# A change to a kernel

A Trainium2 kernel in Tile. Each change is traced through the code before it is run; then its result is given, and at the end why.

## The inputs

From the reference program:

~~~python
D_MODEL = 1024
BATCH = 1
SEQ = 256
DEPTH = 2
CHUNK = 64
Q_BLOCK = 128
HEAD_DIM = 64
A_HEADS = 4
B_HEADS = 8
C_HEADS = 8
IDX_HEADS = 4
IDX_DIM = 64
TOPK_MAX = 256
N_BRANCHES = 3
D_FF = 4 * D_MODEL
PLE_DIM = 256
ROPE_THETA = 10000.0
EPS = 1e-6
A_QK = A_HEADS * 2 * HEAD_DIM
A_V = A_HEADS * 2 * HEAD_DIM
A_WIDTH = A_V
B_WIDTH = B_HEADS * HEAD_DIM
C_WIDTH = C_HEADS * HEAD_DIM
IN_SPLITS = (A_QK, A_QK, A_V, B_WIDTH, B_WIDTH, B_WIDTH, C_WIDTH, C_WIDTH, C_WIDTH,
             IDX_HEADS * IDX_DIM, IDX_DIM, IDX_HEADS, N_BRANCHES * D_MODEL)
W_IN_COLS = (2 * A_QK + A_V + 3 * B_WIDTH + 3 * C_WIDTH + IDX_HEADS * IDX_DIM + IDX_DIM
             + IDX_HEADS + N_BRANCHES * D_MODEL)
RET_HEADS = 4
RET_DK = 128
RET_DV = 256
RET_QK = RET_HEADS * RET_DK
RET_V = RET_HEADS * RET_DV
ROPE_BASE = 10000.0
HG_HEADS = 8
HG_DK = 128
HG_DV = 128
HG_K = HG_HEADS * HG_DK
HG_V = HG_HEADS * HG_DV
HG_BLOCK = 16
SWA_HQ = 16
SWA_HKV = 4
SWA_HD = 64
SWA_WINDOW = 128
def setup_inputs(seed=0):
    out = dict(first_inputs(seed))
    for name, value in second_inputs(seed + 1).items():
        if name != "x":
            out[name + "_2"] = value
    return out
def setup_inputs(seed=0):
    import zlib
    import numpy as np
    out = dict(_drawn_inputs(seed))
    spreads = {}
    factors = {'c_q_norm': 4.73,
     'c_k_norm': 4.968,
     'ple_norm': 4.416,
     'hgrn_norm_g_2': 24.697,
     'swa_sinks_2': 31.155}
    for name, (base, spread) in spreads.items():
        noise = np.random.default_rng([zlib.crc32(name.encode()), seed]).standard_normal(out[name].shape)
        drawn = base * np.exp(spread * noise) if base else spread * noise
        out[name] = __import__('jax').numpy.asarray(drawn.astype(out[name].dtype))
    for name, factor in factors.items():
        out[name] = (out[name] * factor).astype(out[name].dtype)
    return out
~~~

## The kernel

This version passes the check below. Parts that the changes do not touch are left out, as marked.

~~~python
import math
from contextlib import contextmanager
import ml_dtypes
import numpy as np
import concourse.bass as bass
import concourse.tile as tile
from concourse import mybir
from concourse._compat import with_exitstack
F32 = mybir.dt.float32
F32R = mybir.dt.float32r
BF16 = mybir.dt.bfloat16
I32 = mybir.dt.int32
ACT = mybir.ActivationFunctionType
ALU = mybir.AluOpType
AX = mybir.AxisListType
S = 256
D = 1024
KU = 2
NEG = -1.0e30
OUT = -3.0e38
EPS = 1e-6
LN_EPS = 1e-5
ALPHA = 4.0 ** 0.25
MAGIC = 12582912.0
# ... lines 25 to 37 left out
    same = (s // 32) == (t // 32)
# ... lines 39 to 97 left out
class Ker:
    COMMON = {"raw": 5, "whi": 5, "wlo": 5, "x": 2, "aT": 6, "row": 2}
    BLOCK1 = {"s4": 14, "s2": 8}
    BLOCK2 = {"s4": 14, "s2": 8}
    MOE = {"s4": 6, "s2": 4, "raw2": 9, "hp": 6, "s1": 4}
    PSUM = {"mm": 3, "tp": 2, "at": 2, "ov": 1}
    def __init__(self, ctx, tc, I, off):
        self.tc, self.nc, self.I, self.off = tc, tc.nc, I, off
        p = lambda name, **k: ctx.enter_context(tc.tile_pool(name=name, bufs=1, **k))
        self.constp = p("constp")
        self.commonp = p("commonp")
        self.smallp = ctx.enter_context(tc.tile_pool(name="smallp", bufs=8))
        self.psump = p("psump", space=bass.MemoryType.PSUM)
        self.phasep, self.bufs = None, dict(self.COMMON)
        self.c = {}
        self.rawtags, self.nraw = ("raw",), 0
        self.behind, self.powed = None, None
        self.pending = []
    @contextmanager
    def phase(self, name, bufs):
        with self.tc.tile_pool(name=name, bufs=1) as p:
            self.phasep, self.bufs = p, {**self.COMMON, **bufs}
            yield p
        self.phasep = None
    def tl(self, tag, shape, dt=F32, name=None):
        pool = self.commonp if tag in self.COMMON else self.phasep
        return pool.tile(shape, dt, tag=tag, name=name or tag, bufs=self.bufs[tag])
    def s4(self, shape, dt=F32, name="s4"):
        return self.tl("s4", shape, dt, name)
    def s2(self, shape, dt=F32, name="s2"):
        return self.tl("s2", shape, dt, name)
    def x2d(self, name):
        return self.tl("x", [128, 2, D], name=name)
    def ps(self, tag):
        return self.psump.tile([128, 512], F32, tag=tag, name="ps_" + tag, bufs=self.PSUM[tag])
    def small(self, shape, dt=F32, name="sm"):
        return self.smallp.tile(shape, dt, tag="sm%d" % (int(np.prod(shape[1:])) // 33), name=name)
    def consts(self, g, pool, eng):
        a = self.I[g]
        t = pool.tile([128, a.shape[1]], BF16 if g[0] == "h" else F32, name="cst_" + g)
        eng.dma_start(t, a)
        for k, (gg, o, m) in self.off.items():
            if gg == g:
                self.c[k] = t[:, o:o + m]
    def setup(self):
        self.consts("c0", self.constp, self.nc.sync)
        self.consts("h0", self.constp, self.nc.gpsimd)
        self.ident = self.c["ident"]
        self.mhalf = self.constp.tile([128, 16], F32, name="mhalf")
        self.nc.gpsimd.memset(self.mhalf, -0.5)
        self.ident16 = self.c["ident16"]
        self.cmask16 = self.c["cmask16"].rearrange("p (t k) -> p t k", t=2)
    def rep(self, ap1d, name):
        t = self.tl("row", [128, D], name=name)
        self.nc.gpsimd.dma_start(t, ap1d.partition_broadcast(128))
        return t
    def later(self, steps, fn):
        self.pending.append([steps, fn])
    def tick(self, steps=1):
        for p in list(self.pending):
            p[0] -= steps
            if p[0] <= 0:
                self.pending.remove(p)
                p[1]()
    def flush(self):
        while self.pending:
            self.tick(100)
    @staticmethod
    def run(gen):
        while True:
            try:
                next(gen)
            except StopIteration as e:
                return e.value
    @staticmethod
    def need(R, *keys):
        while any(k not in R for k in keys):
            yield "blocked"
    def weave(self, R, main, fill):
        def step():
            return next(fill, "end")
        for ask in main:
            if isinstance(ask, str):
                while ask not in R:
                    assert step() not in ("blocked", "end"), ask
            else:
                for _ in range(ask or 0):
                    if step() in ("blocked", "end"):
                        break
# ... lines 187 to 192 left out
    def order(self, first, then):
        self.tc.add_manual_dep(then.ins, first.ins.name, mybir.DependencyInfo(
            mybir.DependencyClass.NoSync, mybir.DependencyReason.DATA), reason="order")
    def log_tables(self, before, after):
        load = self.nc.scalar.preload_act_table_set("natural_log_exp_and_others")
        self.order(before, load)
        self.order(load, after())
    def rsqrt(self, ss, n, scale, eps):
# ... lines 201 to 204 left out
        if n <= 2:
            self.powed = nc.gpsimd.tensor_tensor(y, v, self.mhalf[:, 0:n], op=ALU.pow)
            return y
        i1 = self.small([128, n], I32, name="ri")
# ... lines 209 to 216 left out
    def split(self, hi, lo, src, scale=None):
        nc = self.nc
        if scale is None:
            nc.scalar.copy(hi, src)
            nc.vector.tensor_sub(lo, src, hi.bitcast(F32))
        else:
            nc.scalar.activation(hi, src, ACT.Copy, scale=scale)
            nc.vector.scalar_tensor_tensor(lo, src, scale, hi.bitcast(F32), op0=ALU.mult, op1=ALU.subtract)
    def tsplit(self, hi, lo, src, kt, scale=None):
        nc = self.nc
        p = self.ps("tp")
        for k in range(kt):
            nc.tensor.transpose(p[:, k * 128:(k + 1) * 128], src[:, k * 128:(k + 1) * 128], self.ident)
        self.split(hi, lo, p[:, 0:kt * 128].rearrange("p (k t) -> p k t", k=kt), scale)
    def y_parts(self, y, name, scale=None):
        hi = self.s4([128, 4, 256], F32R, name=name + "h")
        lo = self.s4([128, 4, 256], F32R, name=name + "l")
        for t in range(2):
            tt = slice(t * 128, (t + 1) * 128)
            self.tsplit(hi[:, :, tt], lo[:, :, tt], y[:, t], 4, scale)
        return hi, lo
    def parts_get(self, parts):
        def get(k, t):
            hi, lo = parts[k // 4]
            tt = slice(t * 128, (t + 1) * 128)
            return hi[:, k % 4, tt], lo[:, k % 4, tt]
        return get
    def wload(self, w, k0, kn, c0, n):
        nc = self.nc
# ... lines 246 to 248 left out
        lo = self.tl("wlo", [128, KU, 512], F32R)
        nc.sync.dma_start(
            raw[:, 0:kn, 0:n],
            w[k0 * 128:(k0 + kn) * 128, c0:c0 + n].rearrange("(k p) n -> p k n", p=128))
        nc.scalar.copy(hi[:, 0:kn, 0:n], raw[:, 0:kn, 0:n])
        sub = nc.vector.tensor_sub(lo[:, 0:kn, 0:n], raw[:, 0:kn, 0:n], hi[:, 0:kn, 0:n].bitcast(F32))
        if self.behind is not None:
            self.order(self.behind, sub)
        return hi, lo
    def wrow(self, w, k):
        nc = self.nc
        raw = self.tl(self.rawtags[self.nraw % len(self.rawtags)], [128, 2, 512], name="raw")
        self.nraw += 1
        hi = self.tl("whi", [128, 2, 512], F32R)
        lo = self.tl("wlo", [128, 2, 512], F32R)
        nc.sync.dma_start(raw.rearrange("p a n -> p (a n)"), w[k * 128:(k + 1) * 128, :])
        nc.scalar.copy(hi, raw)
        nc.vector.tensor_sub(lo, raw, hi.bitcast(F32))
        return hi, lo
    def down(self, aT, w, ks, k_all, acc, ts=(0, 1), hold=False, evac=None):
        def products(k, hl, i, t):
            hi, lo = hl
            for cb in range(2):
                self.mm3(acc[i][cb], aT(k, t), hi[:, cb], lo[:, cb], k == 0, k == k_all - 1)
        held = []
        for k in ks:
            hl = self.wrow(w, k)
            if hold:
                held.append((k, hl))
                continue
            for i, t in enumerate(ts):
                products(k, hl, i, t)
            yield
        for i, t in enumerate(ts):
            for k, hl in held:
                products(k, hl, i, t)
            if evac is not None:
                for cb in range(2):
                    evac(t, cb, acc[i][cb])
    def dense_T(self, aT, w, kt, c0, n, tag):
        nc = self.nc
        ps = [self.ps(tag) for _ in range((n + 255) // 256)]
        for k0 in range(0, kt, KU):
            hi, lo = self.wload(w, k0, KU, c0, n)
            for k in range(k0, k0 + KU):
                ah, al = aT(k)
                for j in range(n // 128):
# ... lines 296 to 298 left out
                    nc.tensor.matmul(o, hi[:, k - k0, cj], ah, start=False, stop=False)
                    nc.tensor.matmul(o, hi[:, k - k0, cj], al, start=False, stop=(k == kt - 1 and (j % 2 == 1 or j == n // 128 - 1)))
            self.tick()
            yield
        return ps
    def mm3(self, out, a, whi, wlo, start, stop):
        nc = self.nc
        ah, al = a
        nc.tensor.matmul(out, ah, wlo, start=start, stop=False)
        nc.tensor.matmul(out, ah, whi, start=False, stop=False)
        nc.tensor.matmul(out, al, whi, start=False, stop=stop)
    def dense(self, aT, w, kt, c0, n, tag="mm", ts=(0, 1), ps=None, k_from=0, k_all=None, hold=0, evac=None):
        if ps is None:
            ps = [self.ps(tag) for _ in ts]
        last = (k_all or kt) - 1
        loads = list(range(0, kt, KU))
        held = []
# ... lines 316 to 325 left out
            self.tick()
            yield
        for i, t in enumerate(ts):
            for j, kk in enumerate(held):
                for k, h, l in kk:
                    self.mm3(ps[i][:, 0:n], aT(k, t), h, l, k == 0, k == last)
                if j % 2:
                    self.tick()
                    yield
            if evac is not None:
                evac(t, ps[i])
        return ps
    def feeder(self, scale=None):
        parts = {}
        def put(t, c, src):
            if c not in parts:
                parts[c] = [self.tl("aT", [128, 4, 256], F32R, name="aT" + n) for n in "hl"]
            tt = slice(t * 128, (t + 1) * 128)
            hi, lo = parts[c]
            self.tsplit(hi[:, :, tt], lo[:, :, tt], src, 4, scale)
        def get(k, t=None):
            tt = slice(0, 256) if t is None else slice(t * 128, (t + 1) * 128)
            return tuple(p[:, k % 4, tt] for p in parts[k // 4])
        return put, get
    def rms_feeder(self, x, gain_ap):
        nc = self.nc
        gain = self.rep(gain_ap, "gain")
        feed, get = self.feeder()
        ss = self.small([128, 2, 2], name="xss")
        def put(t, c):
            cc = slice(c * 512, (c + 1) * 512)
            g = self.s2([128, 512], name="xg")
            nc.vector.tensor_mul(g, x[:, t, cc], gain[:, cc])
            feed(t, c, g)
            sq = self.s2([128, 512], name="xsq")
            nc.scalar.activation(sq, x[:, t, cc], ACT.Square, accum_out=ss[:, t, c:c + 1])
        def rstd():
            s = self.small([128, 2], name="xs")
            nc.vector.tensor_add(s, ss[:, :, 0], ss[:, :, 1])
            return self.rsqrt(s, 2, 1.0 / D, EPS)
        return put, get, rstd
    def ln_feeder(self, r, gname, bname, idx, done):
        nc, I = self.nc, self.I
        ga, ba = (I[gname], I[bname]) if idx is None else (I[gname][idx], I[bname][idx])
        g, b = self.rep(ga, "lng"), self.rep(ba, "lnb")
        st = self.small([128, 2, 2, 6], name="bst")
        seen = [0, 0]
        def put(t, c):
            cc = slice(c * 512, (c + 1) * 512)
            nc.vector.bn_stats(st[:, t, c], r[:, t, cc])
            seen[t] += 1
            if seen[t] < 2:
                return
            mv = self.small([128, 2], name="mv")
            nc.vector.bn_aggr(mv, st[:, t].rearrange("p a b -> p (a b)"))
            rs = self.rsqrt(mv[:, 1:2], 1, 1.0, LN_EPS)
            for c in range(2):
                cc = slice(c * 512, (c + 1) * 512)
                nc.vector.scalar_tensor_tensor(r[:, t, cc], r[:, t, cc], mv[:, 0:1], g[:, cc], op0=ALU.subtract, op1=ALU.mult)
                nc.vector.scalar_tensor_tensor(r[:, t, cc], r[:, t, cc], rs, b[:, cc], op0=ALU.mult, op1=ALU.add)
                done(t, c)
        return put
    def rope_tables(self, pool):
        nc, I = self.nc, self.I
        pi = self.small([128, 2], I32, name="pi")
        nc.gpsimd.dma_start(pi, I["positions"].rearrange("b (t p) -> p (b t)", p=128), allow_slow_non_contiguous=True)
        pf = self.small([128, 2], name="pf")
        nc.vector.tensor_copy(pf, pi)
        ang = pool.tile([128, 2, 32], F32, name="ang")
# ... lines 395 to 397 left out
        for nm, add, post in (("sin", 0.0, 0.0), ("cos", 0.25, math.pi / 2)):
# ... lines 399 to 409 left out
            o = pool.tile([128, 2, 32], F32, name="rope_" + nm)
            nc.scalar.activation(o, r, ACT.Sin)
            self.rope[nm] = o
        ns = pool.tile([128, 2, 32], F32, name="rope_ns")
        nc.vector.tensor_scalar(ns, self.rope["sin"], -1.0, None, op0=ALU.mult)
        self.rope["nsin"] = ns
    def rope_prep(self, i):
        nc, I = self.nc, self.I
        g = self.phasep.tile([128, 5, 64], F32, tag="rgain", name="rgain")
        for j, nm in enumerate(("a_q_norm", "a_k_norm", "c_q_norm", "c_k_norm", "idx_k_norm")):
            nc.gpsimd.dma_start(g[:, j, :], I[nm][i].partition_broadcast(128))
        tab = self.phasep.tile([128, 6, 2, 2, 64], F32, tag="rtab", name="rtab")
        cos, sin, nsin = self.rope["cos"], self.rope["sin"], self.rope["nsin"]
        for j in (5, 4, 2, 3, 0, 1):
            for hf in range(2):
# ... lines 425 to 427 left out
                if j == 5:
                    nc.gpsimd.tensor_copy(tab[:, 5, :, 0, d], cos)
                    nc.gpsimd.tensor_copy(tab[:, 5, :, 1, d], sn)
                else:
                    nc.gpsimd.tensor_tensor(tab[:, j, :, 0, d], cos, g[:, j, d].unsqueeze(1).to_broadcast([128, 2, 32]), op=ALU.mult)
                    nc.gpsimd.tensor_tensor(tab[:, j, :, 1, d], sn, g[:, j, o].unsqueeze(1).to_broadcast([128, 2, 32]), op=ALU.mult)
        return tab
    def rotate(self, out, w, tab, j, t, nh):
        nc = self.nc
        ct = tab[:, j, t, 0, :].unsqueeze(1).to_broadcast([128, nh, 64])
        st = tab[:, j, t, 1, :]
        m2 = self.s2([128, nh, 64], name="rm2")
        for hf in range(2):
            d = slice(32 * hf, 32 * hf + 32)
            o = slice(32 - 32 * hf, 64 - 32 * hf)
            nc.gpsimd.tensor_tensor(m2[:, :, d], w[:, :, o], st[:, d].unsqueeze(1).to_broadcast([128, nh, 32]), op=ALU.mult)
        nc.vector.tensor_mul(out, w, ct)
        nc.vector.tensor_add(out, out, m2)
    def head_rs(self, u, nh):
        nc = self.nc
        ss = self.small([128, 2 * nh], name="hss")
        for t in range(2):
            sq = self.s2([128, nh, 64], name="hsq")
            nc.scalar.activation(sq, u[:, t], ACT.Square)
            nc.vector.tensor_reduce(ss[:, t * nh:(t + 1) * nh], sq, axis=AX.X, op=ALU.add)
        return self.rsqrt(ss, 2 * nh, 1.0 / 64, EPS)
    def qk(self, R, key, aT, w, c0, rstd, tab, j, scale, hold=0):
        nc = self.nc
        ps = yield from self.dense(aT, w, 8, c0, 512, hold=hold)
        rs = rstd() if callable(rstd) else rstd
        u = self.s4([128, 2, 8, 64], name="u")
        for t in range(2):
            nc.scalar.activation(u[:, t], ps[t].rearrange("p (h d) -> p h d", h=8), ACT.Copy, scale=rs[:, t:t + 1])
        v = u
        if tab is not None:
            r = self.head_rs(u, 8)
            v = self.s4([128, 2, 8, 64], name="v")
# ... lines 465 to 467 left out
        def post():
            qT = self.s4([128, 4, 256], name=key + "T")
            for t in range(2):
                p = self.ps("tp")
                vf = v[:, t].rearrange("p h d -> p (h d)")
                for k in range(4):
                    nc.tensor.transpose(p[:, k * 128:(k + 1) * 128], vf[:, k * 128:(k + 1) * 128], self.ident)
                nc.scalar.activation(qT[:, :, t * 128:(t + 1) * 128], p.rearrange("p (k t) -> p k t", k=4), ACT.Copy, scale=scale)
            R[key] = qT
        self.later(1 if tab is None else 6, post)
    def vproj(self, aT, w, c0, rstd):
        nc = self.nc
        ps = yield from self.dense(aT, w, 8, c0, 512)
        v = self.s4([128, 2, 512], name="vv")
        for t in range(2):
            nc.scalar.activation(v[:, t], ps[t], ACT.Copy, scale=rstd[:, t:t + 1])
        return v
    def softmax_quad(self, t, ops, bias, nsink=None):
# ... lines 486 to 489 left out
        z = [self.ps("at").rearrange("p (a k) -> p a k", a=2) for _ in range(2)]
# ... lines 491 to 494 left out
        where, rows = bias
        for m in range(2):
            nc.tensor.matmul(where(z[m]), self.ident16, rows, start=False, stop=True)
        P = []
# ... lines 499 to 507 left out
    def chunk_bias(self, t):
        c0 = 128 * t + 64
        return (lambda z: z[:, :, c0:c0 + 64]), self.cmask16[:, 0, 64:128].unsqueeze(1).to_broadcast([128, 2, 64])
    def transpose_maps(self, maps, t):
        nc = self.nc
        nt = t + 1
        p = self.ps("tp")
        pv = p.rearrange("p (m k q) -> p m k q", m=2, k=2)
        for m, a in enumerate(maps):
            for kt in range(nt):
                nc.tensor.transpose(pv[:, m, kt, :], a[:, kt * 128:(kt + 1) * 128], self.ident)
        o = self.s2([128, 2, 2, 128], name="pT")
        nc.scalar.copy(o[:, :, 0:nt, :], pv[:, :, 0:nt, :])
        return o
    @staticmethod
    def pipeline(first, second, n, gaps):
        first(0)
        yield gaps[0]
        for i in range(n):
            if i + 1 < n:
                first(i + 1)
            yield gaps[1]
            second(i)
            yield gaps[2]
    def branch_b(self, qT, kT, v):
# ... lines 533 to 537 left out
        held = {}
        def strict(a):
            for d0, d1 in diag:
                nc.gpsimd.affine_select(a[:, :, d0:d1], a[:, :, d0:d1], [[0, 2], [1, 128]], ALU.is_ge, 0.0, base=-1, channel_multiplier=-1)
        def scores(p):
            z = [self.ps("at") for _ in range(2)]
# ... lines 544 to 561 left out
        def weights(p):
            zs, na = held[p]
            z = [self.ps("at") for _ in range(2)]
            a = self.s4([128, 2, 384], name="ba")
            for hh in range(2):
                nc.tensor.matmul(z[hh][:, 0:256], ntri, na[:, hh, 0:256], start=True, stop=False)
                nc.tensor.matmul(z[hh][:, 128:256], none, na[:, hh, 256:384], start=False, stop=False)
                nc.tensor.matmul(z[hh][:, 256:384], ntri, na[:, hh, 256:384], start=False, stop=True)
                nc.vector.tensor_add(a[:, hh], zs[:, hh], z[hh][:, 0:384])
            nc.scalar.activation(a, a, ACT.Exp)
            strict(a)
            held[p] = a
        def values(p):
            a = held.pop(p)
            o = self.ps("ov")
            b = [slice(0, 64), slice(64, 128)]
            c = [slice((2 * p + hh) * 64, (2 * p + hh) * 64 + 64) for hh in range(2)]
            for hh in range(2):
                nc.tensor.matmul(o[b[hh], 0:256], v[:, 0, c[hh]], a[:, hh, 0:256], start=True, stop=False)
            for hh in range(2):
                nc.tensor.matmul(o[b[hh], 128:256], v[:, 1, c[hh]], a[:, hh, 256:384], start=False, stop=True)
            self.split(hi[:, p, :], lo[:, p, :], o[:, 0:256])
# ... lines 584 to 595 left out
        return [(hi, lo)]
    def index_proj(self, R, aT, w, rstd, tab):
        nc = self.nc
        ps = yield from self.dense(aT, w, 8, 4608, 324)
# ... lines 600 to 632 left out
        z = [self.ps("at").rearrange("p (a k) -> p a k", a=2) for _ in range(2)]
# ... lines 634 to 648 left out
    def branch_c(self, qT, kT, v, sel):
        nc = self.nc
        y = self.s4([128, 2, 512], name="yc")
        held, o, den = {}, {}, {}
        def maps(i):
            t, g = divmod(i, 2)
            nk = 128 * (t + 1)
            if g == 0:
                den[t] = self.small([128, 8], name="den")
            ops = [[(qT[64 * m:64 * m + 64, 2 * g + a, t * 128:(t + 1) * 128], kT[64 * m:64 * m + 64, 2 * g + a, 0:nk])
                    for a in range(2)] for m in range(2)]
            bias = (lambda z: z[:, :, 0:nk]), sel[:, t, 0:nk].unsqueeze(1).to_broadcast([128, 2, nk])
            P, ss, _ = self.softmax_quad(t, ops, bias)
            nc.vector.reciprocal(den[t][:, 4 * g:4 * g + 4].rearrange("p (a m) -> p m a", a=2), ss)
            held[i] = P
        def values(i):
            t, g = divmod(i, 2)
            if g == 0:
                o[t] = self.ps("ov")
            P = held.pop(i)
# ... lines 669 to 681 left out
    def lambdas(self, pool):
        nc, I = self.nc, self.I
# ... lines 684 to 691 left out
        self.nlam = pool.tile([128, 2], F32, name="nlam")
# ... lines 693 to 696 left out
    def branch_a(self, qT, kT, v, i, gsub):
# ... lines 698 to 700 left out
        held, o, rs = {}, {}, {}
# ... lines 702 to 717 left out
        def values(j):
            t, hp = divmod(j, 2)
            if hp == 0:
                o[t] = self.ps("ov").rearrange("p (h d) -> p h d", h=4)
            P = held.pop(j)
# ... lines 723 to 740 left out
    def gate(self, aT, w, c0, scale):
        nc = self.nc
        out = []
        for cb in range(2):
            ps = yield from self.dense(aT, w, 8, c0 + cb * 512, 512)
            g = self.s4([128, 2, 512], name="g")
            for t in range(2):
                nc.scalar.activation(g[:, t], ps[t], ACT.Tanh, scale=scale[t])
            out.append(g)
        return out
    def gated(self, m, first, y, kt, gates, w, put=None):
        nc = self.nc
        for cb in range(2):
            c = slice(cb * 512, (cb + 1) * 512)
            def evac(t, p):
                if first:
                    nc.vector.scalar_tensor_tensor(m[:, t, c], gates[cb][:, t], 1.0, p, op0=ALU.add, op1=ALU.mult)
                else:
                    tmp = self.s2([128, 512], name="mt")
                    nc.vector.scalar_tensor_tensor(tmp, gates[cb][:, t], 1.0, p, op0=ALU.add, op1=ALU.mult)
                    nc.vector.tensor_add(m[:, t, c], m[:, t, c], tmp)
                if put is not None:
                    put(t, cb, m[:, t, c])
            yield from self.dense(y, w, kt, cb * 512, 512, hold=4 if put is not None and cb else 0, evac=evac)
    def layer1(self, i, x, feed, nxt):
        nc, I = self.nc, self.I
# ... lines 767 to 769 left out
        R = {}
        def rstd():
            R["rstd"] = rstd_of()
            R["hrs"] = self.small([128, 2], name="hrs")
            nc.vector.tensor_scalar(R["hrs"], R["rstd"], 0.5, None, op0=ALU.mult)
            return R["rstd"]
# ... lines 776 to 780 left out
        gsub = self.phasep.tile([128, 128], F32, tag="gsub", name="gsub")
# ... lines 782 to 786 left out
        def main():
            R["yb"] = self.parts_get((yield from self.branch_b(R["bq"], R["bk"], bv)))
            yield "cv"
            yield "ck"
            R["yc"] = self.parts_get((yield from self.branch_c(R["cq"], R["ck"], R["cv"], R["sel"])))
            yield "av"
            yield "ak"
            R["ya"] = self.parts_get((yield from self.branch_a(R["aq"], R["ak"], R["av"], i, gsub)))
        def fill():
            hrs = [R["hrs"][:, t:t + 1] for t in range(2)]
            gate = lambda j: self.gate(aT, w, 4932 + j * D, hrs)
            yield from self.index_proj(R, aT, w, rs, tab)
            yield from self.qk(R, "cq", aT, w, 3072, rs, tab, 2, 0.125)
# ... lines 800 to 814 left out
        x1 = self.x2d("x1")
        put, hT, rstd_m = self.rms_feeder(x1, I["mlp_norm"][i])
        for cb in range(2):
            c = slice(cb * 512, (cb + 1) * 512)
            def evac(t, p):
                nc.vector.tensor_add(x1[:, t, c], x[:, t, c], p)
                put(t, cb)
            run(self.dense(mT, I["w_out"][i], 8, cb * 512, 512, hold=4, evac=evac))
        x2 = self.x2d("x2")
        put, pT, rstd_p = self.rms_feeder(x2, I["ple_norm"][i])
        self.mlp(i, x1, hT, rstd_m, x2, put)
        return self.ple(i, x2, pT, rstd_p, nxt)
    def mlp(self, i, x, aT, rstd, x2, put):
        nc, I = self.nc, self.I
        r2 = self.small([128, 2], name="r2")
        acc = [[self.ps("mm" if (t, cb) != (1, 1) else "ov") for cb in range(2)] for t in range(2)]
        wu, wd = I["w_up"][i], I["w_down"][i]
        prev = None
        def down(g, hT, **k):
            self.run(self.down(lambda k, t: hT(k - 4 * g, t), wd, range(4 * g, 4 * g + 4), 32, acc, **k))
        for g in range(8):
            if g == 0:
                ps = self.run(self.dense(aT, wu, 8, 0, 512, tag="at", hold=4))
                rs = rstd()
                nc.vector.tensor_mul(r2, rs, rs)
                h = self.s4([128, 2, 512], name="hh")
# ... lines 841 to 857 left out
        def evac(t, cb, p):
            c = slice(cb * 512, (cb + 1) * 512)
            nc.vector.scalar_tensor_tensor(x2[:, t, c], p, r2[:, t:t + 1], x[:, t, c], op0=ALU.mult, op1=ALU.add)
            put(t, cb)
        down(*prev, hold=True, evac=evac)
    def ple(self, i, x, aT, rstd, nxt):
        nc, I = self.nc, self.I
        pr = self.s2([128, 2, 256], name="pr")
        nc.gpsimd.dma_start(pr, I["p"][i].rearrange("b (t q) d -> q (b t) d", q=128))
        hi = self.s2([128, 2, 256], F32R, name="pTh")
        lo = self.s2([128, 2, 256], F32R, name="pTl")
        for t in range(2):
            self.tsplit(hi[:, :, t * 128:(t + 1) * 128], lo[:, :, t * 128:(t + 1) * 128], pr[:, t], 2)
        pT = lambda k, t: (hi[:, k, t * 128:(t + 1) * 128], lo[:, k, t * 128:(t + 1) * 128])
        pw = []
        for cb in range(2):
            ps = self.run(self.dense(pT, I["w_ple_proj"][i], 2, cb * 512, 512))
            o = self.s4([128, 2, 512], name="pw")
            for t in range(2):
                nc.scalar.activation(o[:, t], ps[t], ACT.Copy, scale=0.5)
            pw.append(o)
        hrs = self.small([128, 2], name="hrs")
        x3 = self.x2d("x3")
        put, feed = nxt(x3)
        for cb in range(2):
            c = slice(cb * 512, (cb + 1) * 512)
            def evac(t, p):
                if (t, cb) == (0, 0):
                    nc.vector.tensor_scalar(hrs, rstd(), 0.5, None, op0=ALU.mult)
                th = self.s2([128, 512], name="th")
                nc.scalar.activation(th, p, ACT.Tanh, scale=hrs[:, t:t + 1])
                nc.vector.scalar_tensor_tensor(th, th, 1.0, pw[cb][:, t], op0=ALU.add, op1=ALU.mult)
                nc.vector.tensor_add(x3[:, t, c], x[:, t, c], th)
                put(t, cb)
            self.run(self.dense(aT, I["w_ple_gate"][i], 8, cb * 512, 512, hold=4, evac=evac))
        return x3, feed
    def load_x(self):
        x = self.x2d("x0")
        put, get, rstd = self.rms_feeder(x, self.I["attn_norm"][0])
        for t in range(2):
            (self.nc.sync, self.nc.scalar)[t].dma_start(x[:, t], self.I["x"][0, t * 128:(t + 1) * 128, :])
        for t in range(2):
            for c in range(2):
                put(t, c)
        return x, (get, rstd)
    def block1_tables(self):
        self.consts("c1", self.phasep, self.nc.gpsimd)
        self.rope_tables(self.phasep)
        self.lambdas(self.phasep)
    def block1(self, nxt):
        x, feed = self.load_x()
        def again(x3):
            put, get, rstd = self.rms_feeder(x3, self.I["attn_norm"][1])
            return put, (get, rstd)
        x, feed = self.layer1(0, x, feed, again)
        return self.layer1(1, x, feed, nxt)
    def tokmajor(self, aT, w, c0, name):
        ps = yield from self.dense(aT, w, 8, c0, 512)
        o = self.s4([128, 2, 512], name=name)
        for t in range(2):
            self.nc.scalar.copy(o[:, t], ps[t])
        return o
    def silu_gate(self, aT, w, c0, name):
        nc = self.nc
        ps = yield from self.dense(aT, w, 8, c0, 512)
        o = self.s4([128, 2, 512], name=name)
        for t in range(2):
            nc.scalar.activation(o[:, t], ps[t], ACT.Tanh, scale=0.5)
            nc.vector.scalar_tensor_tensor(o[:, t], o[:, t], 1.0, ps[t], op0=ALU.add, op1=ALU.mult)
        return o
    def heads_rms(self, y, nh, d):
        nc = self.nc
        ss = self.small([128, 2 * nh], name="yss")
        for t in range(2):
            sq = self.s2([128, nh, d], name="ysq")
            nc.scalar.activation(sq, y[:, t].rearrange("p (h d) -> p h d", h=nh), ACT.Square)
            nc.vector.tensor_reduce(ss[:, t * nh:(t + 1) * nh], sq, axis=AX.X, op=ALU.add)
        return self.rsqrt(ss, 2 * nh, 1.0 / d, EPS).rearrange("p (t h) -> p t h", t=2)
    def lower_bounds(self):
        nc, I = self.nc, self.I
        b = [self.s4([128, D], name="hb%d" % j) for j in range(2)]
        for j in range(2):
            nc.gpsimd.dma_start(b[j], I["hgrn_lower_bounds_2"][j].partition_broadcast(128))
        m = self.s4([128, D], name="hbm")
        s = self.s4([128, D], name="hbs")
# ... lines 943 to 953 left out
    def hgrn_gates(self, z, copy, hb, lbs):
# ... lines 955 to 957 left out
        nc.vector.scalar_tensor_tensor(e, z, -1.0, z, op0=ALU.mult, op1=ALU.max)
        exp = lambda: nc.scalar.activation(e, e, ACT.Exp, scale=-1.0)
        if hb == 0:
            self.log_tables(copy, exp)
# ... lines 962 to 966 left out
        nc.vector.scalar_tensor_tensor(lf, z, 0.0, e, op0=ALU.min, op1=ALU.subtract)
        if lbs is not None:
            lnlb, ln1m = lbs
            nc.vector.tensor_add(lf, lf, ln1m[:, cc].unsqueeze(1).to_broadcast([128, 2, 512]))
        nc.gpsimd.tensor_tensor(k, lf, z, op=ALU.subtract)
        nc.scalar.activation(k, k, ACT.Exp)
        yield 1
        if lbs is not None:
            lnlb = lnlb[:, cc].unsqueeze(1).to_broadcast([128, 2, 512])
            mx = self.s4([128, 2, 512], name="hmx")
# ... lines 977 to 991 left out
        G = self.small([128, 4, 8], name="hG")
# ... lines 993 to 1000 left out
    def hgrn_scan(self, q, k, v, G):
# ... lines 1002 to 1019 left out
        def scores(t):
            qT, qg, kT = op[t]
            p = self.ps("tp")
            for h in range(4):
                nc.tensor.matmul(p[:, h * 128:(h + 1) * 128], kT[:, h], qT[:, h], start=True, stop=True)
            a = self.s2([128, 4, 128], name="haT")
            nc.gpsimd.memset(a, 0.0)
            nc.vector.copy_predicated(a, self.c["hmask"].bitcast(I32).unsqueeze(1).to_broadcast([128, 4, 128]),
                                      p.rearrange("p (h t) -> p h t", h=4))
            op[t] = a, qg
# ... lines 1030 to 1032 left out
        V = None
        for t in range(2):
            o = self.ps("ov")
            a, qg = op[t]
            for j in range(4):
# ... lines 1038 to 1040 left out
                    u = self.ps("at")
# ... lines 1042 to 1050 left out
                if n < 7:
# ... lines 1052 to 1058 left out
                    V = Vn
# ... lines 1060 to 1072 left out
        ps = yield from self.dense(aT, w, 8, c0, 512)
# ... lines 1074 to 1087 left out
        def post():
            qT = self.s4([128, 4, 256], name=key + "T")
            for t in range(2):
                p = self.ps("tp")
                for h in range(4):
                    nc.tensor.transpose(p[:, h * 128:(h + 1) * 128], ms[t][:, h], self.ident)
                nc.scalar.copy(qT[:, :, t * 128:(t + 1) * 128], p.rearrange("p (k t) -> p k t", k=4))
            R[key] = qT
# ... lines 1096 to 1102 left out
            p = self.ps("at")
# ... lines 1104 to 1111 left out
            o = self.ps("ov")
# ... lines 1113 to 1121 left out
        ps = yield from self.dense(aT, w, 8, 8192, 512)
# ... lines 1123 to 1127 left out
        def post():
            kT = self.s4([128, 4, 256], name="skT")
            for t in range(2):
                p = self.ps("tp")
                for g in range(4):
                    nc.tensor.transpose(p[:, g * 128:(g + 1) * 128], kd[:, t, g].rearrange("p a d -> p (a d)"), self.ident)
                nc.scalar.copy(kT[:, :, t * 128:(t + 1) * 128], p.rearrange("p (g t) -> p g t", g=4))
            R["sk"] = kT, v
# ... lines 1136 to 1139 left out
        held, o, den = {}, {}, {}
# ... lines 1141 to 1162 left out
                o[t] = self.ps("ov")
# ... lines 1164 to 1176 left out
    def layer2(self, layer, h, aT, nxt):
        nc, I = self.nc, self.I
        w = I["w_in_2"][layer]
        R = {}
# ... lines 1181 to 1275 left out
        put = nxt(r)
        for cb in range(2):
            c = slice(cb * 512, (cb + 1) * 512)
            def evac(t, p):
                nc.vector.scalar_tensor_tensor(r[:, t, c], h[:, t, c], ALPHA, p, op0=ALU.mult, op1=ALU.add)
                put(t, cb)
            self.run(self.dense(mT, I["w_o_2"][layer], 8, cb * 512, 512, hold=4, evac=evac))
        return r
    def ffn(self, h, aT, nxt):
        nc, I = self.nc, self.I
        wg, wu, wd = I["ffn_w_gate_2"][0], I["ffn_w_up_2"][0], I["ffn_w_down_2"][0]
        hT = []
        for c0 in range(0, 2816, 512):
# ... lines 1289 to 1293 left out
            else:
                ps = self.run(self.dense_T(aT, wg, 8, c0, n, "mm"))
            for j, p in enumerate(ps):
                nc.scalar.activation(a[:, j], p, ACT.Tanh, scale=0.5)
# ... lines 1298 to 1312 left out
        r = self.x2d("rf")
        put = nxt(r)
        get = self.parts_get(hT)
        for cb in range(2):
            c = slice(cb * 512, (cb + 1) * 512)
            def evac(t, p):
                nc.vector.scalar_tensor_tensor(r[:, t, c], h[:, t, c], ALPHA, p, op0=ALU.mult, op1=ALU.add)
                put(t, cb)
            self.run(self.dense(get, wd, 22, cb * 512, 512, hold=4, evac=evac))
        return r
    def route(self, aT, rw):
        nc = self.nc
        l = self.small([128, 2, 8], name="lg")
        for t in range(2):
            p = self.ps("ov")
            for k in range(8):
                ah, al = aT(k, t)
# ... lines 1330 to 1333 left out
        A = self.phasep.tile([128, 2, 8], F32, name="rtA")
        W = self.phasep.tile([128, 2, 8], F32, name="rtW")
        C = self.phasep.tile([128, 2, 8], F32, name="rtC")
# ... lines 1337 to 1349 left out
        chosen = nc.vector.tensor_scalar(A, rk, 2.0, None, op0=ALU.is_lt)
        p = self.ps("ov")
        stri, one = self.c["stri16"], self.c["one16"]
        nc.tensor.matmul(p[:, 0:8], stri, A16[:, 0], start=True, stop=True)
# ... lines 1354 to 1360 left out
        cnt = self.phasep.tile([128, 1], I32, name="cnt")
        nc.vector.tensor_copy(cnt, mc)
        def weights():
            mx = self.small([128, 2], name="rmx")
            nc.vector.tensor_reduce(mx, l, axis=AX.X, op=ALU.max)
            ex = self.small([128, 2, 8], name="rex")
            nc.vector.tensor_sub(ex, l, mx.unsqueeze(2).to_broadcast([128, 2, 8]))
            nc.scalar.activation(ex, ex, ACT.Exp)
            sm = self.small([128, 2], name="rsm")
            nc.vector.tensor_mul(ex, ex, A)
            nc.vector.tensor_reduce(sm, ex, axis=AX.X, op=ALU.add)
            nc.vector.reciprocal(sm, sm)
            nc.vector.scalar_tensor_tensor(W, ex, 0.5, sm.unsqueeze(2).to_broadcast([128, 2, 8]), op0=ALU.mult, op1=ALU.mult)
        return A, W, C, cnt, weights, chosen
    def gather(self, e, A, C, hp, first):
        nc = self.nc
        P = self.tl("s1", [128, 2, 128], BF16, name="Pe")
# ... lines 1378 to 1383 left out
            nc.vector.tensor_scalar(P[:, t], self.c["slot"], c, A[:, t, e:e + 1], op0=ALU.is_equal, op1=ALU.mult)
        x = []
        for k0 in range(0, 8, 4):
            p = self.ps("tp")
            for k in range(4):
                kk = slice((k0 + k) * 128, (k0 + k + 1) * 128)
                parts = [(t, j) for t in range(2) for j in range(3)]
                for n, (t, j) in enumerate(parts):
                    nc.tensor.matmul(p[:, k * 128:(k + 1) * 128], hp[j][t][:, kk], P[:, t], start=(n == 0), stop=(n == 5))
            x.append(self.tl("aT", [128, 2, 4, 128], F32R, name="xe"))
            self.split(x[-1][:, 0], x[-1][:, 1], p.rearrange("p (k s) -> p k s", k=4))
        PT = self.tl("s1", [128, 2, 128], F32R, name="PeT")
        p = self.ps("tp")
        for t in range(2):
            nc.tensor.matmul(p[:, t * 128:(t + 1) * 128], P[:, t], self.ident16, start=True, stop=True)
        nc.scalar.copy(PT, p[:, 0:256].rearrange("p (t s) -> p t s", t=2))
        return (lambda k, t: (x[k // 4][:, 0, k % 4], x[k // 4][:, 1, k % 4])), PT
    def scatter(self, r, e, W, PT, y):
        nc = self.nc
        hi = self.s4([128, D], F32R, name="yeh")
        lo = self.s4([128, D], F32R, name="yel")
        for cb in range(2):
            c = slice(cb * 512, (cb + 1) * 512)
            self.split(hi[:, c], lo[:, c], y[cb])
        def add():
            for cb in range(2):
                for t in range(2):
                    c = slice(cb * 512, (cb + 1) * 512)
                    p = self.ps("ov")
                    nc.tensor.matmul(p, PT[:, t], lo[:, c], start=True, stop=False)
                    nc.tensor.matmul(p, PT[:, t], hi[:, c], start=False, stop=True)
                    nc.vector.scalar_tensor_tensor(r[:, t, c], p, W[:, t, e:e + 1], r[:, t, c], op0=ALU.mult, op1=ALU.add)
        return add
    def moe(self, h, aT, hp, rw, nxt):
        nc, I = self.nc, self.I
        A, W, C, cnt, weights, chosen = self.route(aT, rw)
        r = self.x2d("rm")
        late = None
        nextx = self.gather(0, A, C, hp, 0)
        weights()
        for t in range(2):
            nc.vector.tensor_scalar(r[:, t], h[:, t], ALPHA, None, op0=ALU.mult)
        for e in range(8):
            xT, PT = nextx
            wg, wu, wd = I["moe_w_gate_2"][0, e], I["moe_w_up_2"][0, e], I["moe_w_down_2"][0, e]
            acc = []
            def down(g, T):
                if not acc:
                    acc.extend(self.ps("at") for _ in range(2))
                self.run(self.down(lambda k, t: (T[:, 0, k - 4 * g], T[:, 1, k - 4 * g]), wd,
                                   range(4 * g, 4 * g + 4), 28, [acc], ts=(0,)))
            prev = None
            for g in range(7):
                self.behind = chosen if (e, g) == (0, 0) else None
                pg = self.run(self.dense(xT, wg, 8, g * 512, 512, ts=(0,)))[0]
                self.behind = None
                a = self.s2([128, 512], name="ma")
                nc.scalar.activation(a, pg, ACT.Tanh, scale=0.5)
                nc.vector.scalar_tensor_tensor(a, a, 1.0, pg, op0=ALU.add, op1=ALU.mult)
                pu = self.run(self.dense(xT, wu, 8, g * 512, 512, ts=(0,)))[0]
                nc.vector.tensor_mul(a, a, pu)
                if g == 1 and late is not None:
                    late()
                if g == 6 and e < 7:
                    nextx = self.gather(e + 1, A, C, hp, 0)
                if prev is not None:
                    down(*prev)
                T = self.s4([128, 2, 4, 128], F32R, name="mhT")
                self.tsplit(T[:, 0], T[:, 1], a, 4)
                prev = (g, T)
            down(*prev)
            late = self.scatter(r, e, W, PT, acc)
        late()
        n = nc.values_load(cnt[0:1, 0:1])
        with self.tc.If(n > 128):
            self.moe_rest(r, A, W, C, hp)
        put = nxt(r)
        for t in range(2):
            for c in range(2):
                put(t, c)
    def moe_rest(self, r, A, W, C, hp):
        nc, I = self.nc, self.I
        for e in range(8):
            xT, PT = self.gather(e, A, C, hp, 128)
            xf = self.s4([128, 8, 128], name="xf")
            for k in range(8):
                xh, xl = xT(k, 0)
                nc.vector.tensor_add(xf[:, k], xh.bitcast(F32), xl.bitcast(F32))
            wg, wu, wd = I["moe_w_gate_2"][0, e], I["moe_w_up_2"][0, e], I["moe_w_down_2"][0, e]
            acc = [self.ps("at") for _ in range(2)]
            def plain(p, a, w, kt, c0, k_from, k_all):
                for k0 in range(0, kt, KU):
                    raw = self.tl("raw", [128, KU, 512], name="raw")
                    b = (k_from + k0) * 128
                    nc.sync.dma_start(raw, w[b:b + KU * 128, c0:c0 + 512].rearrange("(k p) n -> p k n", p=128))
                    for k in range(KU):
                        kk = k_from + k0 + k
                        nc.tensor.matmul(p, a(k0 + k), raw[:, k], start=(kk == 0), stop=(kk == k_all - 1))
            for g in range(7):
                pg = self.ps("mm")
                plain(pg, lambda k: xf[:, k], wg, 8, g * 512, 0, 8)
                a = self.s2([128, 512], name="ma")
                nc.scalar.activation(a, pg, ACT.Tanh, scale=0.5)
                nc.vector.scalar_tensor_tensor(a, a, 1.0, pg, op0=ALU.add, op1=ALU.mult)
                pu = self.ps("mm")
                plain(pu, lambda k: xf[:, k], wu, 8, g * 512, 0, 8)
                nc.vector.tensor_mul(a, a, pu)
                T = self.s2([128, 4, 128], name="mT")
                p = self.ps("tp")
                for k in range(4):
                    nc.tensor.transpose(p[:, k * 128:(k + 1) * 128], a[:, k * 128:(k + 1) * 128], self.ident)
                nc.scalar.copy(T, p.rearrange("p (k s) -> p k s", k=4))
                for cb in range(2):
                    plain(acc[cb], lambda k: T[:, k], wd, 4, cb * 512, 4 * g, 28)
            self.scatter(r, e, W, PT, acc)()
    def feed_into(self, r, gname, bname, idx):
        feed, get = self.feeder()
        put = self.ln_feeder(r, gname, bname, idx, lambda t, c: feed(t, c, r[:, t, c * 512:(c + 1) * 512]))
        return put, get
    def block2(self, h, aT, out):
        nc, I = self.nc, self.I
        with self.phase("block2p", self.BLOCK2) as pool:
            self.consts("c2", pool, nc.gpsimd)
            R = {}
            def to_ffn(r):
                put, R["f"] = self.feed_into(r, "ln_mix_g_2", "ln_mix_b_2", 0)
                return put
            def to_layer(r):
                put, R["l"] = self.feed_into(r, "ln_ffn_g_2", "ln_ffn_b_2", 0)
                return put
            def to_moe(r):
                put, R["m"] = self.feed_into(r, "ln_mix_g_2", "ln_mix_b_2", 1)
                return put
# ... lines 1517 to 1519 left out
        with self.phase("moep", self.MOE) as pool:
            self.consts("c3", pool, nc.gpsimd)
            self.consts("h3", pool, nc.gpsimd)
            raw = self.small([128, 8, 8], name="rtw")
            nc.gpsimd.dma_start(raw, I["moe_router_2"][0].rearrange("(k p) e -> p k e", p=128))
            rw = pool.tile([128, 8, 16], F32R, name="rw")
            self.split(rw[:, :, 0:8], rw[:, :, 8:16], raw)
            self.rawtags = ("raw", "raw2", "raw2")
            hp = [[], [], []]
            for t in range(2):
                rest = self.s4([128, D], name="hrest")
                b = [self.tl("hp", [128, D], BF16, name="hp%d" % j) for j in range(3)]
                nc.scalar.copy(b[0], h[:, t])
                self.order(self.powed, nc.gpsimd.tensor_tensor(rest, h[:, t], b[0], op=ALU.subtract))
                nc.scalar.copy(b[1], rest)
                nc.gpsimd.tensor_tensor(b[2], rest, b[1], op=ALU.subtract)
                for j in range(3):
                    hp[j].append(b[j])
            def to_out(r):
                def done(t, c):
                    cc = slice(c * 512, (c + 1) * 512)
                    (nc.sync, nc.scalar)[c].dma_start(out[0, t * 128:(t + 1) * 128, cc], r[:, t, cc])
                return self.ln_feeder(r, "ln_ffn_g_2", "ln_ffn_b_2", 1, done)
            self.moe(h, R["m"], hp, rw, to_out)
@with_exitstack
def chain_kernel(ctx, tc, I, out, off):
    k = Ker(ctx, tc, I, off)
    k.setup()
    with k.phase("block1p", k.BLOCK1):
        h, aT = k.block1(lambda x3: k.feed_into(x3, "ln_in_g_2", "ln_in_b_2", None))
    k.block2(h, aT, out)
def kernel(**inputs):
# ... lines 1552 to 1558 left out
    for name, a in named.items():
        arrays[f"in_{name}_dram"] = a
        aps[name] = nc.dram_tensor(f"in_{name}_dram", a.shape, mybir.dt.from_np(a.dtype), kind="ExternalInput").ap()
    out = nc.dram_tensor("out_0_dram", (1, S, D), F32, kind="ExternalOutput").ap()
# ... lines 1563 to 1567 left out
~~~

## The check

Each version is built for the chip and then run in the instruction-level simulator with its race detector on. The run must end, and the outputs must be finite and agree with the reference within bounds. A version can fail by a data race, a semaphore race, a deadlock, NaN or inf, wrong values, a read of memory that it has not written, or a refusal by the build. The simulator fills memory that was never written with NaN and refuses most reads of bytes that still belong to an earlier tile. Tile gives a tile its slot at its first write; tiles of one tag take their slots in the order in which the code first writes them, while other ready work may be reordered; a deadlock over slots is found when the kernel is built.

## Change 1, to the kernel above

~~~diff
--- before.py
+++ after.py
@@ -147,9 +147,9 @@
         self.nc.gpsimd.memset(self.mhalf, -0.5)
         self.ident16 = self.c["ident16"]
         self.cmask16 = self.c["cmask16"].rearrange("p (t k) -> p t k", t=2)
-    def rep(self, ap1d, name):
+    def rep(self, ap1d, name, eng=None):
         t = self.tl("row", [128, D], name=name)
-        self.nc.gpsimd.dma_start(t, ap1d.partition_broadcast(128))
+        (eng or self.nc.gpsimd).dma_start(t, ap1d.partition_broadcast(128))
         return t
     def later(self, steps, fn):
         self.pending.append([steps, fn])
@@ -347,9 +347,9 @@
             tt = slice(0, 256) if t is None else slice(t * 128, (t + 1) * 128)
             return tuple(p[:, k % 4, tt] for p in parts[k // 4])
         return put, get
-    def rms_feeder(self, x, gain_ap):
-        nc = self.nc
-        gain = self.rep(gain_ap, "gain")
+    def rms_feeder(self, x, gain_ap, eng=None):
+        nc = self.nc
+        gain = self.rep(gain_ap, "gain", eng)
         feed, get = self.feeder()
         ss = self.small([128, 2, 2], name="xss")
         def put(t, c):
@@ -893,9 +893,10 @@
         return x3, feed
     def load_x(self):
         x = self.x2d("x0")
-        put, get, rstd = self.rms_feeder(x, self.I["attn_norm"][0])
-        for t in range(2):
-            (self.nc.sync, self.nc.scalar)[t].dma_start(x[:, t], self.I["x"][0, t * 128:(t + 1) * 128, :])
+        rows = lambda t: self.I["x"][0, t * 128:(t + 1) * 128, :]
+        self.nc.sync.dma_start(x[:, 0], rows(0))
+        put, get, rstd = self.rms_feeder(x, self.I["attn_norm"][0], self.nc.scalar)
+        self.nc.sync.dma_start(x[:, 1], rows(1))
         for t in range(2):
             for c in range(2):
                 put(t, c)
@@ -1405,14 +1406,16 @@
         for cb in range(2):
             c = slice(cb * 512, (cb + 1) * 512)
             self.split(hi[:, c], lo[:, c], y[cb])
-        def add():
-            for cb in range(2):
-                for t in range(2):
+        def add(tag="ov", put=None):
+            for t in range(2):
+                for cb in range(2):
                     c = slice(cb * 512, (cb + 1) * 512)
-                    p = self.ps("ov")
+                    p = self.ps(tag)
                     nc.tensor.matmul(p, PT[:, t], lo[:, c], start=True, stop=False)
                     nc.tensor.matmul(p, PT[:, t], hi[:, c], start=False, stop=True)
                     nc.vector.scalar_tensor_tensor(r[:, t, c], p, W[:, t, e:e + 1], r[:, t, c], op0=ALU.mult, op1=ALU.add)
+                    if put is not None:
+                        put(t, cb)
         return add
     def moe(self, h, aT, hp, rw, nxt):
         nc, I = self.nc, self.I
@@ -1453,14 +1456,10 @@
                 prev = (g, T)
             down(*prev)
             late = self.scatter(r, e, W, PT, acc)
-        late()
         n = nc.values_load(cnt[0:1, 0:1])
         with self.tc.If(n > 128):
             self.moe_rest(r, A, W, C, hp)
-        put = nxt(r)
-        for t in range(2):
-            for c in range(2):
-                put(t, c)
+        late("mm", nxt(r))
     def moe_rest(self, r, A, W, C, hp):
         nc, I = self.nc, self.I
         for e in range(8):
~~~

### Trace

1. Hunks in order.
   - `rep` gains `eng`; tag "row" (2 slots, [128, 1024] fp32), DMA queue only.
   - `rms_feeder` passes `eng` on.
   - `load_x`: x0 half 0 is issued on sync, then the gain on scalar, then half 1 on sync. Tags "x" and "row".
   - `add(tag, put)`: the loop nest turns from cb-outer to t-outer, the PSUM tag becomes a parameter, and `put(t, cb)` may follow each add. Touches r, PT (tag "s1"), hi/lo (tag "s4") and PSUM.
   - `moe`: `late()` before the If goes. After the If, `late("mm", nxt(r))` performs expert 7's add and the layer norm. The separate put loop goes.

2. `rep` and `rms_feeder`: is the gain DMA legal on the scalar queue? The source is a DRAM row broadcast over 128 partitions, and the destination is an fp32 SBUF tile of equal dtype. The Trainium skill's DMA page ties only cast and accumulate to GpSimd; a repeated source is allowed. There is no cast and no transpose. Other callers omit `eng`, so `(eng or self.nc.gpsimd)` keeps their queue.

3. `load_x`: who writes x and gain before the first read? `put(0, 0)` runs `tensor_mul(g, x[:, t, cc], gain[:, cc])`. x[:, 0] comes from the first sync DMA, x[:, 1] from the second, and gain from the scalar DMA. All three are traced before any `put`. The two x DMAs write disjoint column ranges, so their completion order on sync does not matter between themselves. Each reader gets a dependency on its own writer from Tile. The aT tiles are created lazily in `feeder.put`, so issuing x half 0 before `rms_feeder` skips none of them.

4. `add()` with defaults, at g == 1 of experts 1 to 7. The sequence is now (t,cb) = (0,0),(0,1),(1,0),(1,1). Each trip opens one "ov" bank, uses start=True then stop=True over 512 fp32 columns (2048 bytes, one bank), and VectorE adds into r[:, t, c]. The four regions of r are disjoint, so the nest order changes no sum. "ov" has 1 slot: trip 2's first matmul waits for trip 1's VectorE read, whose inputs are already available. Nothing circular.

5. The final `late("mm", nxt(r))`. Arguments are evaluated first: `to_out` calls `ln_feeder`, which creates g, b on "row" (2 slots) and st on "sm0", all after the If. Then come four "mm" tiles on 3 banks. Trip 4 takes the bank of trip 1 after its VectorE read; that read needs only p, W and r. Total PSUM remains 3+2+2+1 = 8 banks, as no tag is added.

6. Does the norm start on incomplete data? `put(0,0)` runs `bn_stats` on r[:,0,0:512] after that add. `put(0,1)` runs stats on the second half, `seen[0]` becomes 2, and `bn_aggr` with the two `scalar_tensor_tensor` pairs rewrites r[:,0]. Both halves of t=0 have had expert 7's contribution by then. Trips (1,0),(1,1) write only r[:,1]. With the old cb-outer nest `put(0,1)` would still follow both t=0 adds, so either is sound. `put` rebinds its own local `c`, not that of `add`. `done` sends each finished half by sync or scalar DMA after the last write to it, and nothing writes it afterwards.

7. Is a contribution lost or doubled? Expert e's closure is called at g == 1 of e+1 for e = 0..6; expert 7's once after the If. `moe_rest` adds its own parts with `self.scatter(...)()`, default tag and no put. If it runs, it adds before the norm. Addition order changes rounding only.

8. The removed `late()` stood before the If, so expert 7's PT, yeh and yel now stay alive across `moe_rest`. Can that block its slots?
   - "s1" has 4 slots. One is held by PT7, leaving three. `moe_rest` expert 0 takes P0, PT0; expert 1 takes P1 in the third and PT1 needs P0's slot. P0's readers are the gather matmuls of expert 0, all earlier. P2 then takes the slot of PT0 or P1, whose readers also come earlier.
   - "s4" has 6 slots. yeh7 and yel7 hold two, leaving four. Each expert takes xf, yeh, yel: three. Expert 1's xf takes the fourth; its yeh and yel reuse slots of expert 0, whose last readers are in expert 0's scatter. No request needs more than four.

9. That count depends on slots coming from whichever is free. With a strict rotation the 16 main-loop "s1" tiles would put PT7 in slot 3, and `moe_rest`'s PT1 would request slot 3, whose readers follow the If: a cycle. Tile's scheduler is described as allocating from a free pool, so the request is satisfied from P0's slot. A strict cycle therefore does not follow from the printed rules.

10. PSUM across the If: expert 7's acc on "at" is read by `self.split(hi[:, c], lo[:, c], y[cb])` inside `scatter`, which runs at once, before the If. So `moe_rest`'s two "at" banks are not held by the deferred part. The deferred "mm" tiles are first written after the If's "mm" tiles in code order, and they hold nothing beforehand.

11. Reads after the If: hi and lo were fully written by two `split` calls each over 512 columns. PT was written by `nc.scalar.copy(PT, ...)` in gather(7) at g == 6 of expert 6. W is filled by `weights()`, in a phase tile with its own name. Writers are outside the conditional, so a branch not taken leaves no unwritten bytes. The left-out lines of `gather` and `route` may create small tiles, but the deferred closure reads none of them.

12. `values_load(cnt...)` now follows the final `scatter` directly. cnt was written in `route` by `tensor_copy`, so its producer is unchanged, and the load does not depend on the add. SBUF use does not grow.

13. Weighing: the DMA move and the nest swap close on direct lines. The riskiest new access is the matmul read of PT7 and yeh7/yel7 after the If. It closes with the free-pool counts of step 8, three spare "s1" slots and four spare "s4" slots. The remaining doubt is how the builder treats tiles held open across a conditional that reuses their tags; no printed line makes that fail. The forecast is a pass.

Verdict before the run: it passes the check (chance of passing: 81 in 100).

### Result

The version deadlocked.

~~~text
DeadlockException: Deadlock detected!
Tile Pe_28128 (needed by I-28127, BassTileConditionalBlock from kernel.py::1460) is waiting for a slot of tag 's1' of pool 'moep' (bufs=4); only 1 of that tag's slots is held (by PeT_26875), but this control-flow block can't start until as many are free as its body uses.
If the tiles on a line above must be live at the same time, raise bufs= for their tag or give some of them another tag.
  line 1562, in kernel: with tile.TileContext(nc, schedule_with_timeline_sim=True) as tc:
~~~

## Trying a fix

The conditional block needs `Pe_28128` in tag 's1' of `moep`: 4 slots, 1 held by `PeT_26875`. Steps 8 and 9 counted reuse inside the body, but the message requires the slots the body uses to be free before it starts. `moe_rest` makes 16 's1' tiles, so it wants all 4. Removing `late()` before the If leaves expert 7's `PT` unread until after it: the block waits for `PT`, its last reader follows the block. The same slip holds for `yeh` and `yel`: 2 of 6 's4' slots, against 24 tiles in the body. A repair can keep these three out of tags the body uses. Own tags for `PT`, and `whi`/`wlo`, which `moe_rest` never requests, preserve the add fused with the norm.

~~~diff
--- before.py
+++ after.py
@@ -100,5 +100,5 @@
     BLOCK1 = {"s4": 14, "s2": 8}
     BLOCK2 = {"s4": 14, "s2": 8}
-    MOE = {"s4": 6, "s2": 4, "raw2": 9, "hp": 6, "s1": 4}
+    MOE = {"s4": 6, "s2": 4, "raw2": 9, "hp": 6, "s1": 3, "s1z": 1}
     PSUM = {"mm": 3, "tp": 2, "at": 2, "ov": 1}
     def __init__(self, ctx, tc, I, off):
@@ -1374,5 +1374,5 @@
             nc.vector.scalar_tensor_tensor(W, ex, 0.5, sm.unsqueeze(2).to_broadcast([128, 2, 8]), op0=ALU.mult, op1=ALU.mult)
         return A, W, C, cnt, weights, chosen
-    def gather(self, e, A, C, hp, first):
+    def gather(self, e, A, C, hp, first, tag="s1"):
         nc = self.nc
         P = self.tl("s1", [128, 2, 128], BF16, name="Pe")
@@ -1394,5 +1394,5 @@
             x.append(self.tl("aT", [128, 2, 4, 128], F32R, name="xe"))
             self.split(x[-1][:, 0], x[-1][:, 1], p.rearrange("p (k s) -> p k s", k=4))
-        PT = self.tl("s1", [128, 2, 128], F32R, name="PeT")
+        PT = self.tl(tag, [128, 2, 128], F32R, name="PeT")
         p = self.ps("tp")
         for t in range(2):
@@ -1400,8 +1400,8 @@
         nc.scalar.copy(PT, p[:, 0:256].rearrange("p (t s) -> p t s", t=2))
         return (lambda k, t: (x[k // 4][:, 0, k % 4], x[k // 4][:, 1, k % 4])), PT
-    def scatter(self, r, e, W, PT, y):
-        nc = self.nc
-        hi = self.s4([128, D], F32R, name="yeh")
-        lo = self.s4([128, D], F32R, name="yel")
+    def scatter(self, r, e, W, PT, y, tags=("s4", "s4")):
+        nc = self.nc
+        hi = self.tl(tags[0], [128, D], F32R, name="yeh")
+        lo = self.tl(tags[1], [128, D], F32R, name="yel")
         for cb in range(2):
             c = slice(cb * 512, (cb + 1) * 512)
@@ -1449,5 +1449,5 @@
                     late()
                 if g == 6 and e < 7:
-                    nextx = self.gather(e + 1, A, C, hp, 0)
+                    nextx = self.gather(e + 1, A, C, hp, 0, "s1z" if e == 6 else "s1")
                 if prev is not None:
                     down(*prev)
@@ -1456,5 +1456,5 @@
                 prev = (g, T)
             down(*prev)
-            late = self.scatter(r, e, W, PT, acc)
+            late = self.scatter(r, e, W, PT, acc, ("whi", "wlo") if e == 7 else ("s4", "s4"))
         n = nc.values_load(cnt[0:1, 0:1])
         with self.tc.If(n > 128):
~~~

Expert 7's three deferred tiles no longer occupy a tag the block requests, so 's1' and 's4' can drain before it. Space stays level: 3 slots of 's1' plus 1 of 's1z' replace 4, and `yeh`/`yel` fit existing 4096-byte slots. Three 's1' slots cover the old `PT`, `Pe` and the new `PT`. After expert 7, no later code needs `whi` or `wlo`. The main remaining risk is another tile held across the block through left-out lines. Chance of passing: 88 in 100.

The patched version passed the check.

The run confirms that no slot cycle remains and that the outputs agree, in the check and not on a chip. The patch cures the fault and keeps the final add fused with the norm. It gives up one of four "s1" slots in the main loop. The `whi`/`wlo` move was not tested alone, so that "s4" would also have blocked is not proven.

## Why change 1 failed

The deciding rule, that a whole block needs its slots at the start, comes from the message and fits Tile's treatment of an `If` as one discrete unit. The deferred matmuls cannot run ahead of the block: their "mm" tiles follow the body's in first-write order. Before change 1, `late()` ahead of `values_load` put the last reads of all three tiles in front of the block.

On a chip. The build stops while the instructions are being ordered, so no program exists and nothing reaches a chip.

The trace in hindsight. Step 8 went wrong. It asked the right question about `PT`, `yeh` and `yel` staying live across `moe_rest`, then counted slots tile by tile: "`moe_rest` expert 0 takes P0, PT0", with P0's slot reused later. That assumes the body's tiles can be allocated and released one after another around a held slot. An `If` is scheduled as one unit, so its demand on a tag must be met before it starts.

The same step called "s4" safe by the same count. That tag is likely a second block, but the message names only "s1". The patched version moved both sets of tiles at once, so no run shows "s4" alone.

Step 9 argued from the free pool and inherited the same error. Step 13 named this access as the riskiest and its doubt about the conditional was the true point, yet it closed on the step 8 counts.

To carry over. When a change moves a use of a pool tile from before a Tile `If` to after it, compare that tile's tag with the tags the body allocates. The build deadlocks when the tiles held across the block that its body does not use leave fewer of a tag's `bufs` free than its body allocates, up to `bufs`.
